# A change to a kernel

A Trainium2 kernel in raw Bass. Each change is traced through the code before it is run; then its result is given, and at the end why.

## The inputs

From the reference program:

~~~python
D_MODEL = 1024
BATCH = 1
SEQ = 256
DEPTH = 1
N_DIFF_HEADS = 4
DIFF_HEAD_DIM = 64
DIFF_V_DIM = 2 * DIFF_HEAD_DIM
DIFF_WIDTH = N_DIFF_HEADS * DIFF_V_DIM
N_MLSTM_HEADS = 4
MLSTM_QK_DIM = 64
MLSTM_V_DIM = 128
MLSTM_WIDTH = N_MLSTM_HEADS * MLSTM_V_DIM
MIX_WIDTH = DIFF_WIDTH + MLSTM_WIDTH
CONV_WIDTH = 4
CHUNK = 64
Q_BLOCK = 128
D_FF = 4 * D_MODEL
ROPE_THETA = 10000.0
EPS = 1e-6
IN_SIZES = (
    N_DIFF_HEADS * 2 * DIFF_HEAD_DIM,
    N_DIFF_HEADS * 2 * DIFF_HEAD_DIM,
    DIFF_WIDTH,
    N_MLSTM_HEADS * MLSTM_QK_DIM,
    N_MLSTM_HEADS * MLSTM_QK_DIM,
    MLSTM_WIDTH,
    MLSTM_WIDTH,
    N_MLSTM_HEADS,
    N_MLSTM_HEADS,
)
IN_WIDTH = sum(IN_SIZES)
IN_OFFSETS = tuple(int(o) for o in np.cumsum(IN_SIZES)[:-1])
CONV_CH = 2 * N_MLSTM_HEADS * MLSTM_QK_DIM
DEPTH_2 = 2
N_HEADS = 16
HEAD_DIM = D_MODEL // N_HEADS
ROPE_DIM = HEAD_DIM // 4
ROPE_THETA_2 = 500000.0
ATTN_SCALE = HEAD_DIM ** -0.5
N_DIL = len(DILATED_PAIRS)
BAND_BLOCK = 128
def setup_inputs(seed=0):
    out = dict(first_inputs(seed))
    for name, value in second_inputs(seed + 1).items():
        if name != "x":
            out[name + "_2"] = value
    return out
def setup_inputs(seed=0):
    import zlib
    import numpy as np
    out = dict(_drawn_inputs(seed))
    spreads = {}
    factors = {'conv_b': 5.146,
     'b_igate': 8.0,
     'lambda_q2': 5.863,
     'lambda_k2': 8.0,
     'a_q_norm_2': 5.524,
     'a_k_norm_2': 6.022,
     'b_q_norm_2': 7.272,
     'b_k_norm_2': 7.165,
     'ffn_conv_b_2': 8.0,
     'lambda_q1': 8.0,
     'lambda_k1': 8.0}
    for name, (base, spread) in spreads.items():
        noise = np.random.default_rng([zlib.crc32(name.encode()), seed]).standard_normal(out[name].shape)
        drawn = base * np.exp(spread * noise) if base else spread * noise
        out[name] = __import__('jax').numpy.asarray(drawn.astype(out[name].dtype))
    for name, factor in factors.items():
        out[name] = (out[name] * factor).astype(out[name].dtype)
    return out
~~~

## The kernel

This version passes the check below. Parts that the changes do not touch are left out, as marked.

~~~python
from contextlib import ExitStack, contextmanager
import numpy as np
import concourse.bass as bass
import concourse.mybir as mybir
F32 = mybir.dt.float32
F32R = mybir.dt.float32r
ALU = mybir.AluOpType
ACT = mybir.ActivationFunctionType
AX = mybir.AxisListType
P = 128
S = 256
TOK = S // P
D = 1024
KT = D // P
HD = 64
# ... lines 16 to 21 left out
VD = 128
# ... lines 23 to 27 left out
ROT = 16
# ... lines 29 to 50 left out
    for qt in range(TOK):
        tq = token_at[qt * P:(qt + 1) * P][:, None]
        own = token_at[qt * P:(qt + 1) * P][None, :]
        for g, ks in ((0, token_at[None, :]), (1, own), (2, own)):
# ... lines 55 to 91 left out
class Plan:
# ... lines 93 to 116 left out
    def at(self, s, key, k, i=0):
        per = s.per.get(key, 0) if s.trips > 1 else 0
        v = s.base.get(key, 0) + k
        return v if per == 0 else i * per + v
    def filled(self, s, name, i=0):
        bank, n = s.use[name]
        return self.at(s, ("bank", bank), n + 1, i)
    def free(self, s, name, i=0):
        bank, n = s.use[name]
        return self.at(s, ("bank", bank), n, i)
# ... lines 127 to 136 left out
def turn_stage(name, **more):
    return Stage(name, uses=[(f"h{j}", 4 + j) for j in range(4)], counts={"hiT": 8, **more})
def row_out_quarters():
    return [None] * 3 + ["r2"] + [None] * 3 + ["r3"]
def row_out_uses():
    return [("r0", 0), ("r2", 2), ("r1", 1), ("r3", 3)]
# ... lines 143 to 151 stand in the diff
        uses=[("dq0", 0), ("dq1", 1), ("gate_t", 7), ("dk0", 2), ("dk1", 3)]
        + [("mqk0", 4), ("mqk1", 5), ("mqk2", 6), ("mqk3", 7)]
        + [("dv0", 0), ("dv1", 1), ("gate_m", 4), ("qt0", 6), ("qt1", 7), ("mv0", 2), ("mv1", 3)]
        + [("kt0", 6), ("kt1", 7)],
        quarters=[None] * 3 + ["dq1"] + [None] * 3 + ["dk1"] + [None] * 3 + ["mqk3"]
        + [None] * 3 + ["dv1"] + [None] * 3 + ["mv1"],
        counts={"gates": 5, "lnf": 2, "gate_w": 2, "rot": 4, "cv": 4, "conv": 4, "ecv": 1, "mqk": 2, "dve_step": 12,
                "act_step": 2})
    uses = [("mo0", 4), ("mo1", 5)]
    for u in range(2 * NH1):
        uses += [(f"sA{u}", 0), (f"sB{u}", 1), (f"p{u}", 2), (f"o{u}", 3)]
    for h in range(NH1):
        uses += [(f"m{h}", 6), (f"ls{h}", 7)] + ([(f"lo{h - 1}", 6)] if h else [])
    mix = Stage("mix", uses=uses + [(f"lo{NH1 - 1}", 6)], quarters=[None] * 3 + ["mo1"],
                counts={"prob": 8, "pd": 8, "oms": 12, "wm": 4, "gated": 4, "orstd": 1, "osq": 3,
# ... lines 167 to 220 left out
def blocks_kernel(nc, ins, out, at_const, at_col, at_row):
    plan = make_plan()
    st = plan.stage
    at, filled, free = plan.at, plan.filled, plan.free
    with ExitStack() as ctx:
# ... lines 226 to 229 left out
        ps = ctx.enter_context(nc.psum_tensor("ps", [P, 8, 512], F32))
# ... lines 231 to 241 left out
        hid = sb("hid", [P, 4, S])
        qT = sb("qT", [P, 12, S])
        oT_hi = sb("oT_hi", [P, KT, S], F32R)
        oT_lo = sb("oT_lo", [P, KT, S], F32R)
        kT = sb("kT", [P, 12, S])
        vv = sb("vv", [P, TOK, 1536])
        sm = sb("sm", [P, 2, 512])
        prob = sb("prob", [P, 3, 512])
# ... lines 250 to 273 left out
        ident = const("ident")
        gm = xn[0:4, :, :].rearrange("p t (r s) -> p (t r) s", s=S)
        scaled = o_sb[:, 0, :].rearrange("p (f s) -> p f s", s=S)
        diag = o_sb[:, 1, 0:TOK * P].rearrange("p (t c) -> p t c", t=TOK)
        rbc = o_sb[:, 1, TOK * P:TOK * P + S]
        rope_r = o_sb[:, 1, 512:512 + 64 * TOK].rearrange("p (c t d) -> p c t d", c=2, t=TOK)
        pdf = qT[:, 8:11, :]
# ... lines 281 to 286 stand in the diff
                cell[name] = (sum(m for _, m in cell.values()), n)
            a, m = cell[name]
            return small[:, a:a + m]
        mqkT = kT[:, 4:8, :]
        turned_keys = prob
        lsm = hid[:].rearrange("p (a b) s -> p a (b s)", a=2)
        wmat = u32[:].rearrange("p (a s) -> p a s", a=2)
        def vm(tok):
            return vv[:, tok, 512:512 + 4 * 132].rearrange("p (h c) -> p h c", c=132)
        full = [sem(f"full{b}") for b in range(8)]
        drained = [sem(f"drained{b}") for b in range(8)]
        loaded = [sem(f"loaded{q}") for q in range(SLOTS)]
        hi_done = [sem(f"hi_done{q}") for q in range(SLOTS)]
        lo_done = [sem(f"lo_done{q}") for q in range(SLOTS)]
        used = [sem(f"used{q}") for q in range(SLOTS)]
        s = {n: sem(n) for n in (
# ... lines 303 to 309 stand in the diff
            return drained[stg.use[name][0]], filled(stg, name, i)
        def is_free(stg, name, i=0):
            return drained[stg.use[name][0]], free(stg, name, i)
        def bank(stg, name):
            return stg.use[name][0]
        def was_read(stg, n, i):
            by = stg.released[n]
            if isinstance(by, str):
                return is_full(stg, by, i)
# ... lines 319 to 321 left out
        def after_sum(name, rows_):
            return [[is_drained(st[name], f"{rows_}{2 * t + h}") for h in range(2)] for t in range(TOK)]
# ... lines 324 to 345 left out
        def _(sp):
# ... lines 347 to 360 left out
            def load_rows(stg, i, n0, nq, w, t0):
                for q in range(nq):
# ... lines 363 to 365 left out
                    r0 = (t0 + q) * P
# ... lines 367 to 419 left out
            for b, (t, h) in enumerate(((0, 0), (0, 1), (1, 0), (1, 1))):
                sp.wait_ge(*is_drained(st["ffn_b_tail"], f"acc{2 * t + h}"))
# ... lines 422 to 424 left out
        def units_a(hf):
            mask = const("mask_a", "p (t c) -> p t c", dict(t=TOK))
            for pr in range(4):
                for qt in range(TOK):
                    own = slice(qt * P, (qt + 1) * P)
                    yield dict(k=hf * 4 + pr, qt=qt, W=512, mask=mask[:, qt, :], residues=True,
                               scores=[(0, 256, pr, slice(0, S)), (256, 128, 4 + pr, own), (384, 128, 8 + pr, own)],
                               values=[(0, pr * P), (1, pr * P), (qt, 512 + pr * P), (qt, 1024 + pr * P)])
        def units_b(hf):
            mask = const("causal")
            for pr in range(4):
                for qt in range(TOK):
                    W = (qt + 1) * P
                    yield dict(k=hf * 4 + pr, qt=qt, W=W, mask=mask[:, 2 * P - W:2 * P], residues=False,
                               scores=[(0, W, pr, slice(0, W))], values=[(t, pr * P) for t in range(qt + 1)])
        def units_diff():
            for pr in range(NH1):
# ... lines 442 to 455 stand in the diff
            return 3 * g + 1
        @block.tensor
        def _(pe):
            def await_weights(stg, n, i):
                slot = plan.slot(stg, n)
# ... lines 461 to 466 left out
            def dense_rows(stg, i, n0, names, turned=None, tiles=range(KT), after=None, of=(aT_hi, aT_lo), ready=None):
                for k in tiles:
                    if ready:
                        pe.wait_ge(*ready[k])
                    q, kk = divmod(k, 2)
                    slot = await_weights(stg, n0 + q, i)
                    if turned and kk == 0:
                        pe.wait_ge(*is_drained(st[turned], f"h{q}"))
                    wh, wl = (w[:, slot, kk * 512:(kk + 1) * 512] for w in (w_hi, w_lo))
                    for t in range(TOK):
                        o = ps[:, bank(stg, names[t]), :]
                        if k == 0:
                            pe.wait_ge(*is_free(stg, names[t], i))
                        ah, al = (a[:, k, t * P:(t + 1) * P] for a in of)
                        pe.matmul(o, ah, wh, start=(k == 0), stop=False)
                        pe.matmul(o, ah, wl, start=False, stop=False)
                        last = pe.matmul(o, al, wh, start=False, stop=(k == KT - 1))
                        if k == KT - 1:
                            last.then_inc(full[bank(stg, names[t])], 1)
                    if kk == 1 and q < 3:
                        signal(stg, n0 + q, last)
                    if kk == 1 and after and q in after:
                        after[q]()
            def dense_cols(stg, i, n0, names, turned=None, after=None):
                for q in range(4):
                    slot = await_weights(stg, n0 + q, i)
                    if turned:
                        pe.wait_ge(*is_drained(st[turned], f"h{q}"))
                    for kk in range(2):
                        k = 2 * q + kk
                        for f in range(4):
# ... lines 498 to 500 left out
                            if k == 0:
                                pe.wait_ge(*is_free(stg, names[f], i))
# ... lines 503 to 505 left out
                            if k == KT - 1:
                                last.then_inc(full[bank(stg, names[f])], 1)
# ... lines 508 to 511 left out
            def last_rows(stg, n0, name, t, tiles=range(KT), of=(aT_hi, aT_lo)):
                b = bank(stg, name)
                o = ps[:, b, :]
                for k in tiles:
                    q, kk = divmod(k, 2)
                    slot = await_weights(stg, n0 + q, 0)
                    if k == 0:
                        pe.wait_ge(*is_free(stg, name))
# ... lines 520 to 524 left out
                    if k == KT - 1:
                        last.then_inc(full[b], 1)
                    elif t == TOK - 1 and kk == 1:
                        signal(stg, n0 + q, last)
            def last_down(stg, n0, tiles, t, h, release):
                for f in tiles:
# ... lines 531 to 538 left out
                    if end:
                        last.then_inc(full[2 * t + h], 1)
# ... lines 541 to 554 left out
            def turn(stg, src, order, t, ks):
                for k in ks:
                    b = bank(stg, f"h{k // 2}")
                    if t == 0 and k % 2 == 0:
                        pe.wait_ge(*is_free(stg, f"h{k // 2}"))
# ... lines 560 to 566 left out
                    if t == TOK - 1 and k % 2 == 1:
                        last.then_inc(full[b], 1)
            LOW, HIGH = range(KT // 2), range(KT // 2, KT)
            def turn_x(name, ready, t, ks, order=None):
                pe.wait_ge(*ready[t][ks[0] // (KT // 2)])
                turn(st[name], x, order, t, ks)
            def spread_scale(name):
                stg = st[name]
                pe.wait_ge(s["diag"], at(stg, "diag", 1))
                pe.wait_ge(*is_free(stg, "scale"))
# ... lines 577 to 579 left out
                last.then_inc(full[b], 1)
            def pick_scale(name):
                stg = st[name]
                pe.wait_ge(s["rstd"], at(stg, "rstd", 2))
                pe.wait_ge(*is_free(stg, "scale"))
                b = bank(stg, "scale")
# ... lines 586 to 590 left out
                last.then_inc(full[b], 1)
            def scores(stg, un, u):
                banks = [bank(stg, f"s{h}{u}") for h in "AB"]
                for h in "AB":
                    pe.wait_ge(*is_free(stg, f"s{h}{u}"))
                for j, (c, W, g, keys) in enumerate(un["scores"]):
                    for h in range(2):
                        r = slice(h * HD, (h + 1) * HD)
                        last = pe.matmul(ps[:, banks[h], c:c + W], qT[r, g, un["qt"] * P:(un["qt"] + 1) * P],
                                         kT[r, g, keys], start=True, stop=True)
                        if j == len(un["scores"]) - 1:
# ... lines 602 to 640 stand in the diff
                    b = bank(stg, names[h])
                    pe.wait_ge(*is_free(stg, names[h], i))
                    for j in range(2):
                        for t in range(TOK):
                            last = pe.transpose(ps[:, b, j * S + t * P:j * S + (t + 1) * P],
                                                src[:, t, (2 * h + j) * P:(2 * h + j + 1) * P], ident)
                    last.then_inc(full[b], 1)
            pe.wait_ge(s["ident_in"], 16)
            for ks in (LOW, HIGH):
                for t in range(TOK):
                    turn_x("norm_in1", in_ready, t, ks)
            S_ = st["in1"]
            dense_rows(S_, 0, 0, ("dq0", "dq1"), "norm_in1")
            pe.wait_ge(s["const_in"], 16)
            spread_scale("norm_in1")
            pe.wait_ge(s["gate_w"], at(S_, "gate_w", 2))
            pe.wait_ge(*is_free(S_, "gate_t"))
# ... lines 658 to 664 left out
            last.then_inc(full[7], 1)
# ... lines 666 to 669 left out
            pe.wait_ge(*is_free(S_, "gate_m"))
# ... lines 671 to 674 left out
            last.then_inc(full[4], 1)
# ... lines 676 to 682 left out
            for u in range(n + 3):
                if u == 0:
                    dense_rows(S_, 0, 0, ("mo0", "mo1"), tiles=MO_TILES[0])
                    for nm in ("qt0", "qt1", "kt0", "kt1", "dv0", "dv1"):
                        pe.wait_ge(*is_drained(st["in1"], nm))
                if u < n:
                    pr, qt, W = units[u]["head"], units[u]["tok"], units[u]["W"]
                    for c in range(2):
                        r = slice(c * HD, (c + 1) * HD)
                        pe.wait_ge(*is_free(S_, f"s{'AB'[c]}{u}"))
                        pe.matmul(ps[:, c, 0:W], qT[r, pr, qt * P:(qt + 1) * P], kT[r, pr, 0:W],
                                  start=True, stop=True).then_inc(full[c], 1)
                if u == 0:
                    pe.wait_ge(s["const_ready"], 1)
                    pe.wait_ge(s["mqk"], at(st["in1"], "mqk", 2))
                    for nm in ("mv0", "mv1"):
                        pe.wait_ge(*is_drained(st["in1"], nm))
                h, odd = divmod(u, 2)
                if h < NH1 and not odd:
                    pe.wait_ge(*is_free(S_, f"m{h}"))
                    pe.matmul(ps[:, 6, 0:S], sel[0:4, h, :], gm[0:4, 6, :], start=True, stop=True).then_inc(full[6], 1)
                    r0 = (h % 2) * HD
                    pe.wait_ge(*is_free(S_, f"ls{h}"))
                    kk, qq = mqkT[r0:r0 + HD, 2 + h // 2, :], mqkT[r0:r0 + HD, h // 2, :]
                    pe.matmul(ps[:, 7, 0:S], kk[:, 0:P], qq, start=True, stop=True)
                    pe.matmul(ps[:, 7, S:S + P], kk[:, P:S], qq[:, P:S], start=True, stop=True).then_inc(full[7], 1)
                if 1 <= u < len(MO_TILES):
                    dense_rows(S_, 0, 0, ("mo0", "mo1"), tiles=MO_TILES[u])
                if 2 <= u < n + 2:
                    v = u - 2
                    pe.wait_ge(*is_free(S_, f"p{v}"))
                    pe.wait_ge(s["pd"], at(S_, "pd", v + 1))
                    for t in range(units[v]["tiles"]):
                        last = pe.transpose(ps[:, 2, t * P:(t + 1) * P], pdf[:, v % 3, t * P:(t + 1) * P], ident)
                    last.then_inc(full[2], 1)
                if u >= 3:
                    v = u - 3
                    pe.wait_ge(*is_free(S_, f"o{v}"))
                    pe.wait_ge(*is_drained(S_, f"p{v}"))
# ... lines 722 to 724 left out
                    last.then_inc(full[3], 1)
                if h >= 1 and not odd and h <= NH1:
                    g = h - 1
                    pe.wait_ge(*is_free(S_, f"lo{g}"))
                    pe.wait_ge(*is_drained(S_, f"ls{g}"))
# ... lines 730 to 732 left out
                    pe.matmul(ps[:, 6, 256:385], w[:, 2 * P:3 * P], vm(1)[:, g, 0:129],
                              start=False, stop=True).then_inc(full[6], 1)
# ... lines 735 to 772 left out
            def project_heads(S_, groups, units, turned=None, after=None):
                for g in range(groups):
# ... lines 775 to 777 left out
                    elif turned:
                        dense_rows(S_, 0, n, (f"q{g}0", f"q{g}1"), turned, after=after)
                    else:
                        dense_rows(S_, 0, n, (f"q{g}0", f"q{g}1"), tiles=HIGH)
                    dense_rows(S_, 0, n + 4, (f"k{g}0", f"k{g}1"))
                    turn_heads(S_, (f"qt{g}0", f"qt{g}1"), 0, 4 * g + 2)
                    v = (f"v{g}0", f"v{g}1")
                    if g < groups - 1:
                        dense_rows(S_, 0, n + 8, v, tiles=range(KT - 1))
                        turn_heads(S_, (f"kt{g}0", f"kt{g}1"), 0, 4 * g + 4)
                        dense_rows(S_, 0, n + 8, v, tiles=[KT - 1])
                    else:
                        dense_rows(S_, 0, n + 8, v, tiles=range(KT - 3))
                        turn_heads(S_, (f"kt{g}0", f"kt{g}1"), 0, 4 * g + 4)
                        dense_rows(S_, 0, n + 8, v, tiles=[KT - 3])
                        for nm in (f"kt{g}0", f"kt{g}1"):
                            pe.wait_ge(*is_drained(S_, nm))
                        for u in range(2):
# ... lines 796 to 809 stand in the diff
                of = (oT_hi, oT_lo)
                dense_rows(stg, 0, 0, ("r0", "r2"), tiles=HIGH, of=of, ready=heads_ready([st[f"half_{tag}{n}"] for n in range(2)]))
                last_rows(stg, 4, "r1", 0, of=of)
                turn_x(name, ready, 0, LOW)
                turn_x(name, ready, 1, LOW)
                last_rows(stg, 4, "r3", 1, range(4), of)
                turn_x(name, ready, 0, HIGH)
                last_rows(stg, 4, "r3", 1, range(4, KT), of)
            def ffn(tag):
                name = f"norm_ffn_{tag}"
                ready = after_sum(f"out_{tag}", "r")
# ... lines 821 to 873 left out
        def _(act):
# ... lines 875 to 877 left out
            def split(stg, n, i=0):
# ... lines 879 to 883 left out
                act.activation(w_hi[:, slot, :], w_in[:, slot, :], ACT.Copy).then_inc(hi_done[slot], 1)
# ... lines 885 to 890 left out
            def turned(stg, gain, ks=range(KT)):
                for k in ks:
                    if k % 2 == 0:
                        act.wait_ge(*is_full(stg, f"h{k // 2}"))
                    g = 1.0 if gain is None else gain[:, k:k + 1]
                    o = ps[:, bank(stg, f"h{k // 2}"), (k % 2) * S:(k % 2 + 1) * S]
                    act.activation(aT_hi[:, k, :], o, ACT.Copy, scale=g).then_inc(s["hiT"], 1)
            LOW, HIGH = range(KT // 2), range(KT // 2, KT)
# ... lines 899 to 909 left out
            def keep_scale(stg):
                act.wait_ge(*is_full(stg, "scale"))
                b = bank(stg, "scale")
                act.activation(rbc[:], ps[:, b, 0:S], ACT.Copy).then_inc(drained[b], 1)
            def post_square(out_stage, rows_, t, h):
                n = 2 * t + h
                act.wait_ge(*is_full(out_stage, f"{rows_}{n}"))
# ... lines 917 to 924 left out
            def first_split(slot):
                act.wait_ge(loaded[slot], 16)
                act.activation(w_hi[:, slot, :], w_in[:, slot, :], ACT.Copy).then_inc(hi_done[slot], 1)
            def exps(stg, un, u):
                W = un["W"]
                for h in range(2):
                    act.wait_ge(*is_drained(stg, f"s{'AB'[h]}{u}"))
                    sc = score_ring[u % 3][:, h, 0:W]
                    act.activation(sc, sc, ACT.Exp, scale=-1.0, bias=stat(f"nmax{u % 2}", 2)[:, h:h + 1],
                                   accum_out=stat(f"den{u % 2}", 2)[:, h:h + 1]).then_inc(s["prob"], 1)
# ... lines 935 to 955 stand in the diff
                b = bank(stg, name)
                src = ps[:, b, :] if src is None else src
                act.activation(dst, src, ACT.Copy, scale=scale).then_inc(drained[b], 1)
            def evac_q(stg, name, i, j0, scale):
                act.wait_ge(*is_full(stg, name, i))
                b = bank(stg, name)
                v = ps[:, b, :].rearrange("p (j s) -> p j s", j=2)
                last = act.activation(qT[:, j0:j0 + 2, :], v, ACT.Copy, scale=scale)
                last.then_inc(drained[b], 1)
            def evac_k(stg, name, i, j0, scale):
                act.wait_ge(*is_full(stg, name, i))
                b = bank(stg, name)
                act.activation(kT[:, j0:j0 + 2, :], ps[:, b, :].rearrange("p (j s) -> p j s", j=2), ACT.Copy,
                               scale=scale).then_inc(drained[b], 1)
# ... lines 970 to 987 left out
            act.activation(gt_hi[:], gt_in[:], ACT.Copy).then_inc(s["gate_w"], 1)
            act.wait_ge(s["lam"], 1)
            act.activation(stat("elam", 2), stat("dots", 2), ACT.Exp).then_inc(s["lam"], 1)
# ... lines 991 to 1000 left out
            for f in range(4):
                act.wait_ge(*is_drained(S_, f"mqk{f}"))
# ... lines 1003 to 1007 left out
            act.wait_ge(*is_full(S_, "gate_m"))
            act.activation(atok[:, 0, :, :], ps[:, 4, 0:8].rearrange("p (t h) -> p t h", t=2), ACT.Copy)
            act.activation(atok[:, 1, :, :], ps[:, 4, 8:16].rearrange("p (t h) -> p t h", t=2), ACT.Exp,
                           scale=-1.0).then_inc(drained[4], 1)
# ... lines 1012 to 1027 left out
            for u in range(n + 3):
                if u < n:
                    act.wait_ge(*is_drained(S_, f"sB{u}"))
                    if u >= 3:
                        act.wait_ge(s["pd"], at(S_, "pd", u - 2))
                    W = units[u]["W"]
# ... lines 1034 to 1038 left out
                    last.then_inc(s["prob"], 1)
                h, odd = divmod(u, 2)
                if h < NH1 and not odd:
                    if h == 0:
                        act.wait_ge(*is_drained(st["in1"], "gate_m"))
                    act.wait_ge(*is_drained(S_, f"m{h}"))
                    if h >= 2:
                        act.wait_ge(*is_drained(S_, f"ls{h - 2}"))
# ... lines 1047 to 1050 left out
                if 2 <= u < n + 2:
                    v = u - 2
                    act.wait_ge(*is_full(S_, f"p{v}"))
                    if v >= 2:
                        act.wait_ge(*is_full(S_, f"o{v - 2}"))
                    W = units[v]["tiles"] * P
                    act.activation(pts[:, v % 2, 0:W], ps[:, 2, 0:W], ACT.Copy).then_inc(drained[2], 1)
                if u >= 3:
                    v = u - 3
                    un = units[v]
                    act.wait_ge(*is_full(S_, f"o{v}"))
                    act.activation(o_sb[:, un["tok"], un["head"] * P:(un["head"] + 1) * P], ps[:, 3, 0:P],
                                   ACT.Copy).then_inc(drained[3], 1)
                if u in MO_STEPS:
                    split(S_, MO_STEPS.index(u))
                if u in (MO_STEPS[-1] + 1, MO_STEPS[-1] + 2):
                    t = u - MO_STEPS[-1] - 1
                    act.wait_ge(*is_full(S_, f"mo{t}"))
                    act.wait_ge(s["rtok"], at(st["norm_in1"], "rtok", 1))
                    act.activation(sqb[:, t, :], ps[:, 4 + t, :], ACT.Exp, scale=stat("nrstd", 2)[:, t:t + 1])\
                        .then_inc(drained[4 + t], 1)
                    act.wait_ge(*is_drained(S_, f"mo{t}"))
# ... lines 1073 to 1104 left out
            def square_rows(stg, i, n, names):
# ... lines 1106 to 1109 left out
                act.activation(u32[:], hid[:].rearrange("p a b -> p (a b)"), ACT.Square).then_inc(s["u"], 1)
            def hidden_hi(stg, i, n, W=4 * S):
                act.wait_ge(s["u"], at(stg, "u", n, i))
                act.activation(u_hi[:, 0:W], u32[:, 0:W], ACT.Copy).then_inc(s["uhi"], 1)
# ... lines 1114 to 1131 left out
            def project_heads(S_, i, groups, layer, units):
                n = [0]
                nrm = st[f"norm_{'ab'[layer]}"]
                def head_norms(names):
                    if n[0] == 0:
                        act.wait_ge(s["rtok"], at(nrm, "rtok", 1))
                    for t in range(TOK):
                        act.wait_ge(*is_full(S_, names[t], i))
# ... lines 1140 to 1164 left out
            def ffn(tag, layer):
                W = 2 * S
                cw = col(f"cw2{tag}").rearrange("p (j c) -> p j c", c=16)
                def convolve(stg, i, names, j, n):
                    for f in range(4):
                        act.wait_ge(*is_drained(stg, names[f], i))
                        sc = cw[:, bass.ds(j, 1), 4 * f + 2:4 * f + 3].rearrange("p a b -> p (a b)")
                        bi = cw[:, bass.ds(j, 1), 4 * f + 3:4 * f + 4].rearrange("p a b -> p (a b)")
                        act.activation(hid[:, f, :], scaled[:, f, :], ACT.Identity, scale=sc, bias=bi).then_inc(s["cv"], 1)
# ... lines 1174 to 1224 left out
            def out_to_norm(tag):
                stg, nrm = st[f"out_{tag}"], st[f"norm_ffn_{tag}"]
# ... lines 1227 to 1232 left out
                turned(nrm, gain, LOW)
                splits(stg, [5, 6, 7])
                norm_square(ready, 1, 1)
                norm_rstd(nrm, 0)
                norm_rstd(nrm, 1)
                turned(nrm, gain, HIGH)
            for hf in range(2):
                S_ = st[f"half_a{hf}"]
# ... lines 1241 to 1246 stand in the diff
            ffn("a", 0)
            S_ = st["ffn_a_tail"]
            ready, nrm = after_sum(S_.name, "acc"), st["norm_b"]
            norm_square(ready, 0, 0)
            norm_square(ready, 1, 0)
            turned(nrm, col("g_b"), LOW)
# ... lines 1253 to 1255 left out
            norm_rstd(nrm, 0)
            norm_rstd(nrm, 1)
            turned(nrm, col("g_b"), HIGH)
            for hf in range(2):
                S_ = st[f"half_b{hf}"]
# ... lines 1261 to 1266 stand in the diff
            ffn("b", 1)
        @block.gpsimd
        def _(pool):
            for t in range(TOK):
                last = pool.memset(vm(t)[:, :, VD:VD + 1], 1.0)
            last.then_inc(s["const_ready"], 1)
            S_ = st["mix"]
            for t in range(TOK):
                pool.wait_ge(s["sig"], at(S_, "sig", t + 1))
            for g in range(NH1):
# ... lines 1277 to 1293 stand in the diff
            link = chain.link
            def split(stg, n, i=0):
                if stg.q0 + n + SLOTS >= plan.nq:
                    return
                slot = plan.slot(stg, n)
                dve.wait_ge(hi_done[slot], plan.turn(stg, n, i, SLOTS) + 1)
                dve.tensor_tensor(w_lo[:, slot, :], w_in[:, slot, :], w_hi[:, slot, :].bitcast(F32),
                                  ALU.subtract).then_inc(lo_done[slot], 1)
# ... lines 1302 to 1304 left out
            def turned(stg, gain, ks=range(KT)):
                for k in ks:
# ... lines 1307 to 1309 left out
                    b = bank(stg, f"h{k // 2}")
# ... lines 1311 to 1313 left out
                    if k % 2 == 1:
                        ins_.then_inc(drained[b], 1)
            LOW, HIGH = range(KT // 2), range(KT // 2, KT)
# ... lines 1317 to 1326 left out
            def token_scale(stg, src):
                dve.tensor_copy(stat("rtok", 2), src)
                dve.tensor_scalar(stat("rtok8", 2), src, HD ** -0.5, None, ALU.mult).then_inc(s["rtok"], 1)
                dve.wait_ge(s["rtok"], at(stg, "rtok", 1))
            def post_keep(out_stage, rows_, gain, t, h):
# ... lines 1332 to 1334 left out
                dve.tensor_tensor(xn[:, t, sl], ps[:, b, :], gain[:, sl], ALU.mult).then_inc(drained[b], 1)
# ... lines 1336 to 1340 left out
            def post_add(stg, out_stage, rows_, t):
                dve.wait_ge(s["prstd"], at(stg, "prstd", t + 1))
                for h in range(2):
                    sl = slice(h * 512, (h + 1) * 512)
                    dve.wait_ge(*is_drained(out_stage, f"{rows_}{2 * t + h}"))
                    dve.scalar_tensor_tensor(out=x[:, t, sl], in0=xn[:, t, sl], scalar=stat("prstd", 2)[:, t:t + 1],
                                             in1=x[:, t, sl], op0=ALU.mult, op1=ALU.add).then_inc(s["x_new"], 1)
            def sum_half(out_stage, rows_, t, h):
                b = 2 * t + h
                sl = slice(h * 512, (h + 1) * 512)
                dve.wait_ge(*is_full(out_stage, f"{rows_}{b}"))
                dve.tensor_tensor(x[:, t, sl], ps[:, b, :], x[:, t, sl], ALU.add).then_inc(drained[b], 1)
            def first_split(slot):
                dve.wait_ge(hi_done[slot], 1)
                dve.tensor_tensor(w_lo[:, slot, :], w_in[:, slot, :], w_hi[:, slot, :].bitcast(F32),
                                  ALU.subtract).then_inc(lo_done[slot], 1)
            def maxima(stg, un, u):
                W = un["W"]
                if u >= 3:
                    dve.wait_ge(*is_full(stg, f"pB{u - 3}"))
                for h in range(2):
                    b = bank(stg, f"s{'AB'[h]}{u}")
                    dve.wait_ge(*is_full(stg, f"s{'AB'[h]}{u}"))
                    dve.sem_inc(s["unit"], 1)
                    dve.tensor_tensor_reduce(
                        out=score_ring[u % 3][:, h, 0:W], in0=ps[:, b, 0:W], in1=un["mask"], scale=1.0, scalar=BIG,
                        op0=ALU.add, op1=ALU.min, accum_out=stat(f"nmax{u % 2}", 2)[:, h:h + 1])\
                        .then_inc(drained[b], 1)
# ... lines 1369 to 1394 stand in the diff
                j = un["tok"] * 8 + un["head"]
                if v >= 2:
                    dve.wait_ge(s["oms"], at(st["mix"], "oms", counted[v - 2]))
                dve.tensor_tensor_reduce(out=rt[:, v % 2, :], in0=o, in1=o, scale=1.0 / VD, scalar=0.0, op0=ALU.mult,
                                         op1=ALU.add, accum_out=stat("oms", 16)[:, j:j + 1]).then_inc(s["oms"], 1)
# ... lines 1400 to 1405 left out
            turned(nrm, col("g_mix"), LOW)
# ... lines 1407 to 1413 left out
            dve.wait_ge(s["gate_w"], 1)
            dve.tensor_tensor(gt_lo[:], gt_in[:], gt_hi[:].bitcast(F32), ALU.subtract).then_inc(s["gate_w"], 1)
# ... lines 1416 to 1419 left out
            dve.tensor_scalar(stat("nrstd", 2), stat("rstd", 2), -1.0, None, ALU.mult).then_inc(s["rtok"], 1)
            dve.wait_ge(s["rows_in"], 16)
            lam = row("lambda").rearrange("p (v d) -> p v d", v=4)
# ... lines 1423 to 1426 left out
            last.then_inc(s["lam"], 1)
# ... lines 1428 to 1437 left out
            dve.wait_ge(s["lam"], 2)
# ... lines 1439 to 1444 left out
            def rotate_full(names, t, dst):
                dve.wait_ge(*is_full(S_, names[t]))
# ... lines 1447 to 1456 left out
                dve.tensor_tensor(w[:, :, 1, :], v[:, :, 0, :], sin.broadcast_to([P, 8, 32]), ALU.mult)\
                    .then_inc(drained[b], 1)
                dve.wait_ge(drained[b], filled(S_, names[t]))
# ... lines 1460 to 1465 left out
            dve.wait_ge(*is_full(S_, "gate_t"))
            dve.wait_ge(*is_drained(st["norm_in1"], "scale"))
            link(dve.tensor_tensor(gi, ps[0:4, 7, 0:S], rbc[0:4, :], ALU.mult))
            dve.tensor_tensor(gm[0:4, 7, :], ps[0:4, 7, S:2 * S], rbc[0:4, :], ALU.mult).then_inc(drained[7], 1)
            dve.wait_ge(*is_drained(S_, "gate_t"))
# ... lines 1471 to 1473 left out
            dve.tensor_tensor(gm[0:4, 1, :], gm[0:4, 0, :], gm[0:4, 6, :], ALU.subtract).then_inc(s["gates"], 1)
# ... lines 1475 to 1488 left out
            for f in range(4):
                dve.wait_ge(*is_full(S_, f"mqk{f}"))
                dve.tensor_tensor(scaled[:, f, :], ps[:, 4 + f, 0:S], rbc[:], ALU.mult).then_inc(drained[4 + f], 1)
# ... lines 1492 to 1513 left out
            def mlstm_head(g):
                dve.wait_ge(*is_full(S_, f"lo{g}"))
                v = ps[:, 6, :].rearrange("p (t c) -> p t c", t=2)
                den = v[:, :, VD:VD + 1]
# ... lines 1518 to 1538 left out
            for u in range(n + 4):
                if u < n:
                    W = units[u]["W"]
# ... lines 1542 to 1545 left out
                        dve.sem_inc(s["unit"], 1)
# ... lines 1547 to 1559 left out
                if 1 <= u <= n:
                    v = u - 1
                    r = stat(f"rden{v % 2}", 2)
                    W = units[v]["W"]
# ... lines 1564 to 1639 left out
            def project_heads(S_, i, groups, layer, units):
                n = [0]
                def head_norms(names, which, j):
                    for t in range(TOK):
# ... lines 1644 to 1656 left out
                        r1, r2 = (rt[:, c, :].rearrange("p (h d) -> p h d", d=ROT) for c in range(2))
# ... lines 1658 to 1680 left out
            def ffn(tag):
                W = 2 * S
# ... lines 1683 to 1803 left out
def lay_out(inputs):
# ... lines 1805 to 1808 left out
    unit = {n: np.asarray(v) for n, v in inputs.items()}
# ... lines 1810 to 1839 left out
    return packed, at_col, np.ascontiguousarray(np.concatenate(list(rows.values()))[None], dtype=np.float32), at_row
# ... lines 1841 to 1860 left out
~~~

## The check

Each version is built for the chip and then run in the instruction-level simulator with its race detector on. The run must end, and the outputs must be finite and agree with the reference within bounds. A version can fail by a data race, a semaphore race, a deadlock, NaN or inf, wrong values, a read of memory that it has not written, or a refusal by the build. The simulator fills memory that was never written with NaN and refuses most reads of bytes that still belong to an earlier tile.

## Change 1, to the kernel above

~~~diff
--- before.py
+++ after.py
@@ -143,9 +143,11 @@
 def attention_uses(n):
     out = []
     for u in range(n):
-        out += [(f"sA{u}", 2 * (u % 2)), (f"sB{u}", 2 * (u % 2) + 1), (f"pA{u}", 4), (f"pB{u}", 5), (f"o{u}", 6 + u % 2)]
+        out += [(f"sA{u}", 2 * (u % 2)), (f"sB{u}", 2 * (u % 2) + 1), (f"pA{u}", 4), (f"pB{u}", 5)]
+        if u % 2:
+            out.append((f"o{u // 2}", 6 + u // 2 % 2))
     return out
-ATTENTION_COUNTS = {"prob": 16, "rd": 8, "pn": 16, "ohi": 8}
+ATTENTION_COUNTS = {"prob": 16, "rd": 8, "bc": 4, "ohi": 4, "olo": 4}
 def make_plan():
     in1 = Stage(
         "in1",
@@ -281,6 +283,10 @@
         gi = qT[0:4, 11, :]
         score_ring = (sm[:], xq[:], sqb[:])
         turned_ring = (prob[:, 0:2, :], pts[:])
+        pdf = qT[:, 8:11, :]
+        gi = qT[0:4, 11, :]
+        sums_over = [hid[:, j, :] for j in range(2)]
+        headed = [hid[:, 2 + j, :] for j in range(2)]
         cell = {}
         def stat(name, n=1):
             if name not in cell:
@@ -303,7 +309,7 @@
             "x_in0", "x_in1", "ident_in", "cols_in", "const_in", "rows_in", "gate_in", "stored", "ln_norm", "ln_post", "hiT", "mh", "ms", "rstd", "diag", "rtok", "conv", "act_step", "dve_step",
             "gates", "lnf", "rot", "cv", "ecv", "mqk", "sig", "gated", "prob", "pd", "oms", "wm",
             "orstd", "osq", "sq", "ms8", "rs8", "silu", "u", "uhi", "ulo", "msq", "pms", "prstd", "x_new",
-            "lam", "const_ready", "gate_w", "unit", "rd", "pn", "ohi")}
+            "lam", "const_ready", "gate_w", "unit", "rd", "bc", "ohi", "olo")}
         def is_full(stg, name, i=0):
             return full[stg.use[name][0]], filled(stg, name, i)
         def is_drained(stg, name, i=0):
@@ -442,14 +448,11 @@
                 for qt in range(TOK):
                     yield dict(tok=qt, head=pr, W=(qt + 1) * P, tiles=qt + 1,
                                values=[(t, vv[:, t, pr * P:(pr + 1) * P]) for t in range(qt + 1)])
-        def heads_of(psum, un):
-            o = psum[:, 0:P]
-            return o.rearrange("p (r s c) -> p r s c", s=4, c=16) if un["residues"] else o
         def heads_to(a, un):
-            v, qt = a[:, un["k"], :], un["qt"]
-            if un["residues"]:
-                return v.rearrange("p (c s r) -> p r s c", s=4, r=4)[:, 2 * qt:2 * qt + 2, :, :]
-            return v[:, qt * P:(qt + 1) * P]
+            v = a[:, un["k"], :]
+            return v.rearrange("p (c s r) -> p r s c", s=4, r=4) if un["residues"] else v
+        def heads_from(a, un):
+            return a.rearrange("p (r s c) -> p r s c", s=4, c=16) if un["residues"] else a
         MO_TILES = ((0, 1, 2), (3,), (4,), (5,), (6,), (7,))
         MO_STEPS = tuple(u for q in range(4) for u, tiles in enumerate(MO_TILES) if 2 * q + 1 in tiles)
         def oms_at_head(g):
@@ -602,39 +605,48 @@
                             last.then_inc(full[banks[h]], 1)
             def attention(stg, units, v_names, behind):
                 n = len(units)
-                for u in range(2, n + 3):
-                    if u < n:
-                        scores(stg, units[u], u)
-                    if 2 <= u < n + 2:
-                        v = u - 2
+                for u in range(1, n + 2):
+                    if u + 1 < n:
+                        scores(stg, units[u + 1], u + 1)
+                    if u <= n:
+                        v = u - 1
                         for h in range(2):
                             b = bank(stg, f"p{'AB'[h]}{v}")
                             pe.wait_ge(*is_free(stg, f"p{'AB'[h]}{v}"))
-                            pe.wait_ge(s["pn"], at(stg, "pn", 2 * v + h + 1))
+                            pe.wait_ge(s["prob"], at(stg, "prob", 2 * v + h + 1))
                             for t in range(len(units[v]["values"])):
                                 last = pe.transpose(ps[:, b, t * P:(t + 1) * P],
                                                     score_ring[v % 3][:, h, t * P:(t + 1) * P], ident)
                             last.then_inc(full[b], 1)
-                    if u >= 3:
-                        v = u - 3
-                        b = bank(stg, f"o{v}")
-                        pe.wait_ge(*is_free(stg, f"o{v}"))
+                    if u >= 2:
+                        v = u - 2
+                        j, qt = divmod(v, 2)
+                        b = bank(stg, f"o{j}")
+                        if qt == 0:
+                            pe.wait_ge(*is_free(stg, f"o{j}"))
                         for h in "AB":
                             pe.wait_ge(*is_drained(stg, f"p{h}{v}"))
                         if v == 0:
                             for nm in v_names:
                                 pe.wait_ge(*is_drained(stg, nm))
                         values = units[v]["values"]
-                        for j, (t, c) in enumerate(values):
+                        for m, (t, c) in enumerate(values):
                             for h in range(2):
-                                last = pe.matmul(ps[h * HD:(h + 1) * HD, b, 0:P], vv[:, t, c + h * HD:c + (h + 1) * HD],
-                                                 turned_ring[v % 2][:, h, j * P:(j + 1) * P],
-                                                 start=(j == 0), stop=(j == len(values) - 1))
-                        last.then_inc(full[b], 1)
+                                pe.matmul(ps[h * HD:(h + 1) * HD, b, qt * P:(qt + 1) * P],
+                                          vv[:, t, c + h * HD:c + (h + 1) * HD],
+                                          turned_ring[v % 2][:, h, m * P:(m + 1) * P],
+                                          start=(m == 0), stop=(m == len(values) - 1))
+                        pe.wait_ge(s["rd"], at(stg, "rd", v + 1))
+                        for h in range(2):
+                            last = pe.matmul(ps[h * HD:(h + 1) * HD, b, S + qt * P:S + (qt + 1) * P],
+                                             stat(f"rden{v % 3}", 2)[:, h:h + 1].broadcast_to([P, HD]), ident,
+                                             start=True, stop=True)
+                        if qt == 1:
+                            last.then_inc(full[b], 1)
                     if u in behind:
                         behind[u]()
             def heads_ready(halves):
-                return [is_drained(halves[k // 4], f"o{2 * (k % 4) + 1}") for k in range(KT)]
+                return [(s["olo"], at(halves[k // 4], "olo", k % 4 + 1)) for k in range(KT)]
             def turn_heads(stg, names, i, n_rot, src=xq):
                 pe.wait_ge(s["rot"], at(stg, "rot", n_rot, i))
                 for h in range(2):
@@ -796,14 +808,10 @@
                             scores(S_, units[u], u)
                             dense_rows(S_, 0, n + 8, v, tiles=[KT - 2 + u])
             def next_queries(stg):
-                def tiles(ks):
-                    return lambda: dense_rows(stg, 0, 0, ("q00", "q01"), tiles=ks)
-                return {8: tiles((0, 1)), 9: tiles((2, 3))}
+                return {8: lambda: dense_rows(stg, 0, 0, ("q00", "q01"), tiles=LOW)}
             def first_out(tag):
-                def tiles(ks):
-                    return lambda: dense_rows(st[f"out_{tag}"], 0, 0, ("r0", "r2"), tiles=ks, of=(oT_hi, oT_lo),
-                                              ready=heads_ready([st[f"half_{tag}{n}"] for n in range(2)]))
-                return {8: tiles((0, 1)), 9: tiles((2, 3))}
+                return {8: lambda: dense_rows(st[f"out_{tag}"], 0, 0, ("r0", "r2"), tiles=LOW, of=(oT_hi, oT_lo),
+                                              ready=heads_ready([st[f"half_{tag}{n}"] for n in range(2)]))}
             def project_out(tag):
                 stg, name = st[f"out_{tag}"], f"norm_ffn_{tag}"
                 ready = after_sum(f"out_{tag}", "r")
@@ -935,21 +943,23 @@
             def attention(stg, units):
                 n = len(units)
                 for u in range(1, n + 3):
-                    if 2 <= u < n + 2:
-                        v = u - 2
+                    if u <= n:
+                        v = u - 1
                         W = len(units[v]["values"]) * P
                         b = bank(stg, f"pA{v}")
                         act.wait_ge(*is_full(stg, f"pA{v}"))
-                        if v >= 2:
-                            act.wait_ge(*is_full(stg, f"o{v - 2}"))
                         act.activation(turned_ring[v % 2][:, 0, 0:W], ps[:, b, 0:W], ACT.Copy).then_inc(drained[b], 1)
-                    if u < n:
-                        exps(stg, units[u], u)
-                    if u >= 3:
-                        v = u - 3
-                        b = bank(stg, f"o{v}")
-                        act.wait_ge(*is_full(stg, f"o{v}"))
-                        act.activation(heads_to(oT_hi, units[v]), heads_of(ps[:, b, :], units[v]), ACT.Copy)\
+                    if u + 1 < n:
+                        exps(stg, units[u + 1], u + 1)
+                    if u >= 3 and u % 2:
+                        j = (u - 3) // 2
+                        act.wait_ge(*is_full(stg, f"o{j}"))
+                        act.activation(sums_over[j % 2], ps[:, bank(stg, f"o{j}"), S:2 * S], ACT.Copy)\
+                            .then_inc(s["bc"], 1)
+                    if u >= 4 and u % 2 == 0:
+                        j = (u - 4) // 2
+                        act.wait_ge(*is_drained(stg, f"o{j}"))
+                        act.activation(heads_to(oT_hi, units[2 * j]), heads_from(headed[j % 2], units[2 * j]), ACT.Copy)\
                             .then_inc(s["ohi"], 1)
             def evac_v(stg, name, i, dst, scale, src=None):
                 act.wait_ge(*is_full(stg, name, i))
@@ -1241,6 +1251,7 @@
                 chain.enter(S_, 0)
                 units = list(units_a(hf))
                 project_heads(S_, 0, NG, 0, units)
+                exps(S_, units[1], 1)
                 attention(S_, units)
                 chain.leave()
             out_to_norm("a")
@@ -1261,6 +1272,7 @@
                 chain.enter(S_, 0)
                 units = list(units_b(hf))
                 project_heads(S_, 0, 1, 1, units)
+                exps(S_, units[1], 1)
                 attention(S_, units)
                 chain.leave()
             out_to_norm("b")
@@ -1277,17 +1289,16 @@
                 pool.wait_ge(s["oms"], at(S_, "oms", oms_at_head(g)))
                 o = o_sb[:, :, 512 + g * P:512 + (g + 1) * P]
                 pool.tensor_tensor(o, o, sqb[:, :, g * P:(g + 1) * P], ALU.mult).then_inc(s["gated"], 1)
-            def normalise(stg, units):
-                for u, un in enumerate(units):
-                    pool.wait_ge(s["rd"], at(stg, "rd", u + 1))
-                    for h in range(2):
-                        p_ = score_ring[u % 3][:, h, 0:un["W"]]
-                        pool.tensor_scalar(p_, p_, stat(f"rden{u % 2}", 2)[:, h:h + 1], None, ALU.mult)\
-                            .then_inc(s["pn"], 1)
+            def low_parts(stg, units):
+                for j in range(3):
+                    un = units[2 * j]
+                    pool.wait_ge(s["ohi"], at(stg, "ohi", j + 1))
+                    pool.tensor_tensor(heads_to(oT_lo, un), heads_from(headed[j % 2], un),
+                                       heads_to(oT_hi, un).bitcast(F32), ALU.subtract).then_inc(s["olo"], 1)
             for hf in range(2):
-                normalise(st[f"half_a{hf}"], units_a(hf))
+                low_parts(st[f"half_a{hf}"], list(units_a(hf)))
             for hf in range(2):
-                normalise(st[f"half_b{hf}"], units_b(hf))
+                low_parts(st[f"half_b{hf}"], list(units_b(hf)))
         @block.vector
         def _(dve):
             chain = Chain(dve, "dve_step")
@@ -1369,26 +1380,29 @@
             def attention(stg, units):
                 n = len(units)
                 for u in range(1, n + 3):
-                    if 2 <= u < n:
-                        maxima(stg, units[u], u)
-                    if 1 <= u <= n:
+                    if u <= n:
                         v = u - 1
-                        dve.wait_ge(s["prob"], at(stg, "prob", 2 * v + 2))
-                        dve.reciprocal(stat(f"rden{v % 2}", 2), stat(f"den{v % 2}", 2)).then_inc(s["rd"], 1)
-                    if 2 <= u < n + 2:
-                        v = u - 2
                         W = len(units[v]["values"]) * P
                         b = bank(stg, f"pB{v}")
+                        dve.wait_ge(s["prob"], at(stg, "prob", 2 * v + 2))
+                        dve.reciprocal(stat(f"rden{v % 3}", 2), stat(f"den{v % 2}", 2)).then_inc(s["rd"], 1)
+                        if u + 1 < n:
+                            maxima(stg, units[u + 1], u + 1)
                         dve.wait_ge(*is_full(stg, f"pB{v}"))
-                        if v >= 2:
-                            dve.wait_ge(*is_full(stg, f"o{v - 2}"))
                         dve.tensor_copy(turned_ring[v % 2][:, 1, 0:W], ps[:, b, 0:W]).then_inc(drained[b], 1)
-                    if u >= 3:
-                        v = u - 3
-                        b = bank(stg, f"o{v}")
-                        dve.wait_ge(s["ohi"], at(stg, "ohi", v + 1))
-                        dve.tensor_tensor(heads_to(oT_lo, units[v]), heads_of(ps[:, b, :], units[v]),
-                                          heads_to(oT_hi, units[v]).bitcast(F32), ALU.subtract).then_inc(drained[b], 1)
+                    if u >= 3 and u % 2:
+                        j = (u - 3) // 2
+                        b = bank(stg, f"o{j}")
+                        dve.wait_ge(s["bc"], at(stg, "bc", j + 1))
+                        if j >= 2:
+                            dve.wait_ge(s["olo"], at(stg, "olo", j - 1))
+                        dve.tensor_tensor(headed[j % 2], ps[:, b, 0:S], sums_over[j % 2], ALU.mult)\
+                            .then_inc(drained[b], 1)
+                un = units[n - 2]
+                dve.wait_ge(s["ohi"], at(stg, "ohi", n // 2))
+                dve.wait_ge(s["olo"], at(stg, "olo", n // 2 - 1))
+                dve.tensor_tensor(heads_to(oT_lo, un), heads_from(headed[(n // 2 - 1) % 2], un),
+                                  heads_to(oT_hi, un).bitcast(F32), ALU.subtract).then_inc(s["olo"], 1)
             def sum_square(un, v, counted):
                 dve.wait_ge(*is_drained(st["mix"], f"o{v}"))
                 o = o_sb[:, un["tok"], un["head"] * P:(un["head"] + 1) * P]
~~~

### Trace

1. The hunks in order.
 - `attention_uses`: o0..o3, one per unit pair, bank 6 + j%2. Counts become rd 8, bc 4, ohi 4, olo 4; pn goes.
 - Names: `sums_over` = hid[:,0:2], `headed` = hid[:,2:4]; `pdf` and `gi` are repeated.
 - Semaphores: pn is replaced by bc and olo.
 - `heads_to`/`heads_from` cover 256 columns.
 - PE attention: loop u = 1..9, transposes unnormalised scores, and adds a broadcast of `rden{v%3}` into columns S.. of the o bank. `heads_ready` uses olo.
 - `next_queries`/`first_out`: all LOW tiles at u=8.
 - ACT: `exps(1)` moves before the loop; new copies to sums_over and oT_hi.
 - Pool: `low_parts` replaces `normalise`.
 - DVE: reciprocal into three cells, multiply into headed, last low part.

2. Bank counts. For u=1,3,5,7 the name is o0,o1,o2,o3, in banks 6,7,6,7. PE takes `is_free(o{j})` at qt=0 and increments `full[b]` once at qt=1. DVE increments `drained[b]` once per j. One fill and one drain per use agree with the plan.

3. Does the broadcast break accumulation? For j=0, the value matmuls of unit 0 write columns 0:128, with start on the first for each h. h=0 and h=1 sit in quadrants 0-1 and 2-3. The group closes before the rden matmul starts on columns 256:384. The Trainium skill's PSUM page says first_mm clears bits over the bank, not data, so columns 0:128 survive. Unit 1 then opens 128:256 and closes it, then writes 384:512. No open group is interrupted.

4. Value of the broadcast. The stationary operand is `rden[:,h:h+1].broadcast_to([P, HD])`, moving is ident, so out[m,q] = rden[q,h] over rows h*64..h*64+63. DVE multiplies columns 0:256 by it. That is the same division by den, moved after the value product. For residues, 256 = r4·s4·c16 and index q = r*64+s*16+c; the old qt slice took r = 2qt..2qt+1, so the full view lands at the same addresses.

5. First trips. Scores 0 and 1 are done in `project_heads`; PE u=1 does scores(2) and transposes unit 0 after prob 1 and 2. ACT runs exps(1) where the old u=1 trip ran it, then exps(2..7) at u=1..6. DVE maxima(2..7) run at u=1..6. Every unit gets one exps and one maxima, so prob reaches 16.

6. Removed wait `is_full(o{v-2})` before writes to `turned_ring[v%2]`: can unit v-2 still be read? Its value matmuls are PE trip u=v; transposes of v are trip v+1. ACT and DVE wait `pA{v}`/`pB{v}` full. The TensorE page says matmuls complete in program order, so a full p{v} covers the reads. Closed.

7. score_ring: `maxima(3)` overwrites slot 0 after `is_full(pB0)`. Pool no longer writes there. nmax0: maxima(2) follows prob 2, set by exps(0). den0: exps(2) waits the drain by maxima(2), issued after reciprocal(0) on the in-order DVE queue, with the same order as before.

8. `rden{v%3}`: may reciprocal(3) overwrite rden0 before PE reads it for unit 0? PE reads it at trip 2. DVE at trip 3 waits pB2, transposed at PE trip 3, before reciprocal(3) at DVE trip 4. Closed. At v=7 (rden1), reader 4 is at PE trip 6 and DVE trip 7 waited pB6 from PE trip 7. Across halves, DVE waits bc 4, which needs o3 full, so all readers are done. Each read follows `rd >= v+1`.

9. sums_over and headed. ACT writes sums_over[j%2] at u=3,5,7,9; before j=2 (u=7) it waited drained o0 at u=4. At u=10 it waits drained o3, which clears the next half. DVE writes headed[0] for j=2 after olo 1: Pool finished j=0, itself after ohi 1, so ACT finished too. j=3 waits olo 2. The final DVE subtraction waits ohi 4, which passed through drained o3, so its own earlier write is complete; it also waits olo 3. The next half finds both headed slots read.

10. The o bank at reading: ACT reads columns 256:512 after full, increments bc, then DVE reads. PE refills after drained. No two engines meet in the bank.

11. Sharing of olo: Pool adds 1..3, and DVE waits for 3 before adding 4. Pool's next increment needs the next half's ohi, which follows a later DVE drain. PE waits 1..4 on half k//4. Order is fixed. oT_lo is now written by Pool, but only after a PE full of the current half, behind any older PE reads of oT_lo.

12. Deadlock, middle trip u=5. PE: scores(6) needs maxima(4), DVE trip 3; p4 needs p3 drained, trip 4; values 3 need rd 4, DVE trip 4; then full o1. ACT trip 5: p4, exps(6) behind maxima(6), then full o1. DVE trip 5: prob 10, maxima(6), pB4, then bc 2 from ACT trip 5. ACT trip 6 waits drained o1 from DVE trip 5. All arrows point back. DVE trip 7 waits olo 1, needing ACT trip 4. Last trips: PE 9 gives o3, ACT 9 gives bc 4, DVE drains, ACT 10 gives ohi 4, DVE ends.

13. `behind` at u=8: LOW tiles now precede unit 7's values. scores(7) was at PE trip 6, p7 is transposed in trip 8 already. The old code opened these same banks at u=8, before p7, so they wait on no later p use. `first_out` LOW waits half 0's olo 1..4, which need nothing from half 1. HIGH waits half 1 after its attention. The weight splits are on lines left out.

14. Operands. Pool reads hid and oT_hi and writes oT_lo, all SBUF. The DVE multiply has one PSUM input. The stationary broadcast reads SBUF at step 0; the Trainium skill does not say it is refused. `rden2` adds two columns to `small`, whose width is on a line left out. Lines of `project_heads` are also left out, so whether it uses hid is not checked; mix uses precede through drains.

15. Weighing. No ordering gap, miscount or value error appears. The riskiest new access is the PE read of rden by unit v against reciprocal(v+3), closed by `dve.wait_ge(*is_full(stg, f"pB{v}"))` one trip earlier. Residual doubt lies in the hidden width of `small` and hidden uses of hid. The forecast is a pass.

Verdict before the run: it passes the check (chance of passing: 83 in 100).

### Result

The version passed the check.

## Why change 1 passed

A near version deadlocked:

~~~text
DeadlockException: Deadlock detected!
simulate(): machine quiescent with 31 timeline(s) still parked — deadlock:
  core 0 I-2753: parked on SemWait { wait: SyncWait { sync_type: semaphore, id: 112, ant_name: Some("drained4"), wait_mode: sem_ge_imm, wait_value: Some(19), wait_reg: None }, receive_overhead_ns: 12 }
  core 0 I-319: parked on SemWait { wait: SyncWait { sync_type: semaphore, id: 124, ant_name: Some("lo_done0"), wait_mode: sem_ge_imm, wait_value: Some(35), wait_reg: None }, receive_overhead_ns: 0 }
[cut]
~~~

From that version to this one:

~~~diff
--- before.py
+++ after.py
@@ -606,7 +606,7 @@
             def attention(stg, units, v_names, behind):
                 n = len(units)
-                for u in range(2, n + 2):
-                    if u < n:
-                        scores(stg, units[u], u)
+                for u in range(1, n + 2):
+                    if u + 1 < n:
+                        scores(stg, units[u + 1], u + 1)
                     if u <= n:
                         v = u - 1
@@ -944,6 +944,4 @@
                 n = len(units)
                 for u in range(1, n + 3):
-                    if u < n:
-                        exps(stg, units[u], u)
                     if u <= n:
                         v = u - 1
@@ -952,4 +950,6 @@
                         act.wait_ge(*is_full(stg, f"pA{v}"))
                         act.activation(turned_ring[v % 2][:, 0, 0:W], ps[:, b, 0:W], ACT.Copy).then_inc(drained[b], 1)
+                    if u + 1 < n:
+                        exps(stg, units[u + 1], u + 1)
                     if u >= 3 and u % 2:
                         j = (u - 3) // 2
@@ -1252,4 +1252,5 @@
                 units = list(units_a(hf))
                 project_heads(S_, 0, NG, 0, units)
+                exps(S_, units[1], 1)
                 attention(S_, units)
                 chain.leave()
@@ -1272,4 +1273,5 @@
                 units = list(units_b(hf))
                 project_heads(S_, 0, 1, 1, units)
+                exps(S_, units[1], 1)
                 attention(S_, units)
                 chain.leave()
@@ -1379,6 +1381,4 @@
                 n = len(units)
                 for u in range(1, n + 3):
-                    if 2 <= u < n:
-                        maxima(stg, units[u], u)
                     if u <= n:
                         v = u - 1
@@ -1387,4 +1387,6 @@
                         dve.wait_ge(s["prob"], at(stg, "prob", 2 * v + 2))
                         dve.reciprocal(stat(f"rden{v % 3}", 2), stat(f"den{v % 2}", 2)).then_inc(s["rd"], 1)
+                        if u + 1 < n:
+                            maxima(stg, units[u + 1], u + 1)
                         dve.wait_ge(*is_full(stg, f"pB{v}"))
                         dve.tensor_copy(turned_ring[v % 2][:, 1, 0:W], ps[:, b, 0:W]).then_inc(drained[b], 1)
~~~

The place most easily broken is the first trip. The change transposes one trip earlier, `v = u - 1`, so unit 0 is transposed only if the PE loop runs u = 1. `for u in range(1, n + 2)` gives that, and `scores(stg, units[u + 1], u + 1)` then issues units 2 to 7, since 0 and 1 were scored in `project_heads`.

The near version kept `range(2, n + 2)`. Its first trip had v = 1, so pA0 and pB0 were never filled. Before filling pA1, PE waits for `is_free` on bank 4, which needs the drain of pA0. ACT performs that drain only after `act.wait_ge(*is_full(stg, "pA0"))` (written in the code with `{v}`), and no earlier PE instruction fills it. The message shows a wait on `drained4` for 19. That this is PE at pA1 is likely: the message names no engine, and the base count of bank 4 rests on lines left out. The `lo_done0` wait is likely a follower.

The rule comes from the code: each named bank use must be filled once and drained once, because the next use waits on that count. In the passing version each of the 8 units gets its transposes, fills and drains. The simulator pass settles nothing about the chip.

The trace in hindsight. Step 5 decided it: PE trip 1 does scores(2) and transposes unit 0. The near version had no such trip: it issued scores(2) at u = 2, and it never transposed unit 0. Step 12 followed a middle trip and found every wait pointing back. Steps 5, 13 and 14 rest partly on left-out lines: who runs exps(0) and maxima(0) and (1), the weight splits and the banks of `q00` and `q01`, the width of `small`, and other uses of `hid`. The result settles, for the simulator, that `small` has room, that the build takes the broadcast stationary operand, and that no reported race touches `hid`. That operand remains open for the chip, not run.

To carry over. When a software-pipelined loop's stage moves from `v = u - 2` to `v = u - 1`, run its first trip by hand on every engine and check that unit 0 is still produced for the engine that waits for it.
